# A change to a kernel

A Trainium2 kernel in raw Bass. Each change is traced through the code before it is run; then its result is given, and at the end why.

## The inputs

From the reference program:

~~~python
D_MODEL = 1024
BATCH = 1
SEQ = 512
DEPTH = 1
CHUNK = 64
HEAD_DIM = 64
N_HEADS_SB = 8
N_HEADS_CA = 8
D_SB = N_HEADS_SB * HEAD_DIM
D_CA = N_HEADS_CA * HEAD_DIM
D_MIX = D_SB + D_CA
QUERY_BLOCK = 128
LEFT_CHUNKS = 8
BAND = (LEFT_CHUNKS + 1) * CHUNK
REL_CLIP = 128
N_GROUPS = 4
EXPERTS_PER_GROUP = 8
TOP_K = 2
D_EXPERT = 256
LN_EPS = 1e-5
DEEPNORM_ALPHA = (2.0 * DEPTH) ** 0.25
DEEPNORM_BETA = (8.0 * DEPTH) ** -0.25
kernel_name = "hybrid_stickbreak_chunkrel_hmoe_deepnorm"
_drawn_inputs = setup_inputs
def setup_inputs(seed: int = 0) -> dict:
    key = jax.random.key(seed)
    ks = jax.random.split(key, 16)
    f32 = jnp.float32
    d = D_MODEL
    x = jax.random.normal(ks[0], (BATCH, SEQ, d), f32)
    w_in = jax.random.normal(ks[1], (DEPTH, d, 3 * D_SB + 3 * D_CA), f32) * d ** -0.5
    col_scale = jnp.concatenate([
        jnp.ones((2 * D_SB,), f32), jnp.full((D_SB,), DEEPNORM_BETA, f32),
        jnp.ones((2 * D_CA,), f32), jnp.full((D_CA,), DEEPNORM_BETA, f32)])
    w_in = w_in * col_scale
    w_out = jax.random.normal(ks[2], (DEPTH, D_MIX, d), f32) * D_MIX ** -0.5 * DEEPNORM_BETA
    rel_bias = jax.random.normal(ks[3], (DEPTH, N_HEADS_CA, 2 * REL_CLIP + 1), f32) * 0.1
    ln1_g = 1.0 + 0.01 * jax.random.normal(ks[4], (DEPTH, d), f32)
    ln1_b = 0.01 * jax.random.normal(ks[5], (DEPTH, d), f32)
    w_group = jax.random.normal(ks[6], (DEPTH, d, N_GROUPS), f32) * d ** -0.5
    b_group = 0.01 * jax.random.normal(ks[7], (DEPTH, N_GROUPS), f32)
    w_expert = jax.random.normal(ks[8], (DEPTH, N_GROUPS, d, EXPERTS_PER_GROUP), f32) * d ** -0.5
    b_expert = 0.01 * jax.random.normal(ks[9], (DEPTH, N_GROUPS, EXPERTS_PER_GROUP), f32)
    eshape = (DEPTH, N_GROUPS, EXPERTS_PER_GROUP)
    w_gate = jax.random.normal(ks[10], eshape + (d, D_EXPERT), f32) * d ** -0.5
    w_up = jax.random.normal(ks[11], eshape + (d, D_EXPERT), f32) * d ** -0.5 * DEEPNORM_BETA
    w_down = jax.random.normal(ks[12], eshape + (D_EXPERT, d), f32) * D_EXPERT ** -0.5 * DEEPNORM_BETA
    ln2_g = 1.0 + 0.01 * jax.random.normal(ks[13], (DEPTH, d), f32)
    ln2_b = 0.01 * jax.random.normal(ks[14], (DEPTH, d), f32)
    return {"x": x, "w_in": w_in, "w_out": w_out, "rel_bias": rel_bias,
            "ln1_g": ln1_g, "ln1_b": ln1_b, "w_group": w_group, "b_group": b_group,
            "w_expert": w_expert, "b_expert": b_expert, "w_gate": w_gate, "w_up": w_up,
            "w_down": w_down, "ln2_g": ln2_g, "ln2_b": ln2_b}
def setup_inputs(seed=0):
    import zlib
    import numpy as np
    out = dict(_drawn_inputs(seed))
    spreads = {}
    factors = {'rel_bias': 8.0,
     'ln1_g': 4.53,
     'ln1_b': 4.153,
     'b_group': 8.0,
     'b_expert': 8.0,
     'ln2_g': 5.481,
     'ln2_b': 5.744}
    for name, (base, spread) in spreads.items():
        noise = np.random.default_rng([zlib.crc32(name.encode()), seed]).standard_normal(out[name].shape)
        drawn = base * np.exp(spread * noise) if base else spread * noise
        out[name] = __import__('jax').numpy.asarray(drawn.astype(out[name].dtype))
    for name, factor in factors.items():
        out[name] = (out[name] * factor).astype(out[name].dtype)
    return out
~~~

## The kernel

This version passes the check below. Parts that the changes do not touch are left out, as marked.

~~~python
from contextlib import ExitStack
import concourse.bass as bass
from concourse import mybir
F32 = mybir.dt.float32
F32R = mybir.dt.float32r
BF16 = mybir.dt.bfloat16
I32 = mybir.dt.int32
ALU = mybir.AluOpType
ACT = mybir.ActivationFunctionType
AX = mybir.AxisListType
P = 128
NEG = -1e30
# ... lines 13 to 16 left out
def build(nc, x, w_in, w_out, rel_bias, ln1_g, ln1_b, w_group, b_group, w_expert, b_expert,
          w_gate, w_up, w_down, ln2_g, ln2_b, out):
    DEPTH, D, _ = w_in.shape
    S = x.shape[1]
    T = S // P
    KD = D // P
# ... lines 23 to 26 left out
    HEADS_CA = rel_bias.shape[1]
    REL = rel_bias.shape[2]
    CLIP = REL // 2
    G = w_group.shape[2]
    EG = w_expert.shape[3]
    E = G * EG
    F = w_gate.shape[4]
    FB = F // P
    ALPHA = (2.0 * DEPTH) ** 0.25
    SCALE = DH ** -0.5
    SLOTS = 64
# ... lines 38 to 53 left out
    with ExitStack() as ctx:
        base = (nc.sbuf_base + 63) // 64 * 64
        top = [base]
        def at(name, shape, dt, offset):
            return nc.alloc_sbuf_tensor_at(name, shape, dt, offset=offset)
# ... lines 59 to 62 left out
            return (n + 31) // 32 * 32
        def sb(name, shape, dt=F32):
            t = at(name, shape, dt, top[0])
            top[0] += size(shape, dt)
            return t
        def sem(name):
            return ctx.enter_context(nc.semaphore(name))
        hx = sb("hx", [P, T, D])
        gain_off = top[0]
        gain = sb("gain", [P, D])
# ... lines 73 to 78 stand in the diff
        nmean = sb("nmean", [P, 2 * T])
        row_sq = sb("row_sq", [P, 2 * T])
        std = sb("std", [P, 2 * T])
        rstd = sb("rstd", [P, 2 * T])
# ... lines 83 to 88 stand in the diff
        idx_get = sb("idx_get", [SLOTS, XES], I32)
        idx_put = sb("idx_put", [SLOTS, 2], I32)
        iota_i = sb("iota_i", [P, SLOTS], I32)
        iota_f = sb("iota_f", [P, SLOTS])
        iota_big = sb("iota_big", [P, EG])
        before = sb("before", [P, P], BF16)
        ones = sb("ones", [P, P], BF16)
        ids_i = sb("ids_i", [P, 2, T, 2], I32)
        ids_f = sb("ids_f", [P, 2, T, 2])
        ids_at = sb("ids_at", [P, 2 * T, 2, E])
        logit = sb("logit", [P, T, G + E])
        gmax = sb("gmax", [P, T])
        gdif = sb("gdif", [P, T, G])
        gexp = sb("gexp", [P, T, G])
# ... lines 103 to 107 left out
        gone = sb("gone", [P, T, G])
        picked = sb("picked", [P, T, G, EG])
# ... lines 110 to 121 left out
        ranked = at("ranked", [P, 2, T, E], F32, y_rows_off)
# ... lines 123 to 130 left out
        arena = (top[0] + 63) // 64 * 64
        top[0] = arena
# ... lines 133 to 135 left out
        bias = sb("bias", [P, HEADS_CA, S])
        turned = at("turned", [P, HEADS_CA, NEAR], F32, top[0])
# ... lines 138 to 147 left out
        mask_off = top[0]
# ... lines 149 to 151 left out
        arena_end = top[0] = max(top[0], arena + RING * SLOT + XES * D * 4 + 5 * 1024)
        at_rank = at("at_rank", [P, 2 * T, SLOTS], F32, y_rows_off + 1024)
        line = at("line", [HEADS_CA, LINE], F32, mask_off)
        rb = at("rb", [HEADS_CA, REL], F32, mask_off + 4096)
        assert top[0] <= nc.sbuf_usable_end, (top[0], nc.sbuf_usable_end)
        gate_w, up_w, down_w = [], [], []
        for r in range(RING):
            o = arena + r * SLOT
            gate_w.append(at(f"gate_w{r}", [P, KD, F], F32, o))
            up_w.append(at(f"up_w{r}", [P, KD, F], F32, o + KD * F * 4))
            down_w.append(at(f"down_w{r}", [P, FB, D], F32, o + 2 * KD * F * 4))
        last_slot = arena + (RING - 1) * SLOT
        gain2 = at("gain2", [P, D], F32, last_slot)
        shift2 = at("shift2", [P, D], F32, last_slot + D * 4)
        xe_off = arena + RING * SLOT
        xe = at("xe", [SLOTS, XES, D], F32, xe_off)
        top[0] = xe_off + XES * D * 4
        silu_g = sb("silu_g", [P, 2, F])
        hid = sb("hid", [SLOTS, 2, F])
        hidT = sb("hidT", [P, 2, FB, SLOTS])
        assert top[0] <= nc.sbuf_usable_end
        hT = at("hT", [P, KD, S], F32, arena_end - KD * S * 4)
        first_y = at("first_y", [P, T, D], F32, arena)
        second_y = at("second_y", [P, T, D], F32, arena + T * D * 4)
        bank = ctx.enter_context(nc.psum_tensor("bank", [P, 8, 512], F32))
        SC = bank[:, 0:2, :]
        TR = [bank[:, 2, :], bank[:, 3, :]]
        PQ, PK = bank[:, 4, :], bank[:, 5, :]
        PV = bank[:, 6, :]
        YT = bank[:, 7, :]
        XE = bank[:, 6, :].rearrange("p (c s) -> p c s", c=KD)
        GATE = [bank[0:SLOTS, 4 + i, 0:F] for i in range(2)]
        UP = [bank[SLOTS:2 * SLOTS, 4 + i, 0:F] for i in range(2)]
        HT = [bank[:, 2 + i, 0:FB * SLOTS].rearrange("p (b s) -> p b s", b=FB) for i in range(2)]
        DN = [[bank[j * SLOTS:(j + 1) * SLOTS, i, :] for j in range(2)] for i in range(2)]
# ... lines 187 to 197 left out
        s_sc = sem("s_sc")
        s_z = sem("s_z")
        s_fail = sem("s_fail"); s_masked = sem("s_masked"); s_scan = sem("s_scan"); s_one = sem("s_one")
        s_p = sem("s_p")
        s_mx = sem("s_mx"); s_nmx = sem("s_nmx"); s_inv = sem("s_inv")
        s_tr = [sem("s_tr0"), sem("s_tr1")]
        s_wT = [sem("s_wT0"), sem("s_wT1")]
        s_pv = [sem("s_pv0"), sem("s_pv1")]
        s_y = sem("s_y"); s_yt = sem("s_yt"); s_yTh = sem("s_yTh"); s_yTl = sem("s_yTl")
        s_mix = sem("s_mix")
# ... lines 208 to 213 stand in the diff
        s_onehot = sem("s_onehot"); s_rank = sem("s_rank"); s_passes = sem("s_passes")
        s_slots = sem("s_slots"); s_empty = sem("s_empty"); s_lower = sem("s_lower"); s_slotted = sem("s_slotted"); s_idx = sem("s_idx")
        s_xe0 = sem("s_xe0")
        s_gate_w = [sem(f"s_gate_w{r}") for r in range(RING)]
        s_up_w = [sem(f"s_up_w{r}") for r in range(RING)]
        s_down_w = [sem(f"s_down_w{r}") for r in range(RING)]
        s_gidx = sem("s_gidx"); s_pidx = sem("s_pidx")
        s_get = [sem(f"s_get{a}") for a in range(XES)]
        s_xeT = sem("s_xeT"); s_xeTs = sem("s_xeTs")
        s_gu = sem("s_gu"); s_silu = sem("s_silu"); s_prod = sem("s_prod")
# ... lines 224 to 227 left out
        s_scaled = sem("s_scaled")
# ... lines 229 to 249 left out
        def _(sp):
            for t in range(T):
                sp.dma_start(hx[:, t, :], x_v[:, t, :]).then_inc(s_x[t], 16)
# ... lines 253 to 258 left out
                src = bass.AP(w_in_v.tensor, w_in_v[:, n, 2 * D_SB:2 * D_SB + 1].offset,
                              [[3 * D, P], [3 * D_SB, 2], [1, D_SB]])
                sp.dma_start(raw[:, n % 2, :].rearrange("p (g j) -> p g j", g=2), src).then_inc(s_raw[n % 2], 16)
            for first_col, first_pair, pairs in ((0, 0, PAIRS_SB), (3 * D_SB, PAIRS_SB, PAIRS - PAIRS_SB)):
                with sp.Fori(0, pairs) as i:
                    for j in range(2):
                        chunk_free(FIRST_QK + 2 * first_pair + j + 2 * i)
                        sp.nop(nofuse=True)
                        src = w_in_v[:, :, ds(first_col + (1 - j) * D_SB + P * i, P)]
                        sp.dma_start(raw[:, j, :].rearrange("p (c m) -> p c m", c=KD), src).then_inc(s_raw[j], 16)
# ... lines 269 to 274 stand in the diff
                        sp.dma_start(w_route[:, :, 0:G], w_group[0].rearrange("(p c) g -> p c g", p=P)
                                     ).then_inc(s_rw, 16)
                        for g in range(G):
                            sp.dma_start(w_route[:, :, G + g * EG:G + (g + 1) * EG],
                                         w_expert[0, g].rearrange("(p c) e -> p c e", p=P)).then_inc(s_rw, 16)
            def expert_matrix(r, e, which):
                one = slice(e, e + 1) if isinstance(e, int) else ds(e, 1)
                if which == 0:
                    sp.dma_start(gate_w[r][:, :, :].rearrange("p c f -> p (c f)"),
                                 w_gate_v[:, one, :].rearrange("p e n -> p (e n)")).then_inc(s_gate_w[r], 16)
# ... lines 285 to 307 left out
            for t in range(T):
                sp.wait_ge(s_h, t + 1)
                sp.dma_start(h_v[:, t, :], hx[:, t, :]).then_inc(s_hst, 16)
# ... lines 311 to 331 left out
            sp.dma_start(gain2[:, :], everywhere(ln2_g[0], D)).then_inc(s_vec2, 16)
            sp.dma_start(shift2[:, :], everywhere(ln2_b[0], D)).then_inc(s_vec2, 16)
            sp.wait_ge(s_passes, 1)
            n_passes = sp.value_load(passes_i[0:1, 0:1], min_val=0, max_val=S // SLOTS)
# ... lines 336 to 347 left out
            for t in range(T):
                if t < T - 1:
                    sp.wait_ge(s_h, T + t + 1)
                else:
                    sp.wait_ge(s_last, 1)
                sp.dma_start(out_v[:, t, :], hx[:, t, :]).then_inc(s_out, 16)
            sp.wait_ge(s_out, 16 * T)
        @block.gpsimd
        def _(pool):
            pool.dma_start(rb[:, :], rel_bias[0]).then_inc(s_rb, 16)
            pool.memset(ident[:, :], 0.0).then_inc(s_ident, 1)
            pool.wait_ge(s_ident, 1)
            pool.affine_select(out=ident[:, :], in_=ident[:, :], compare_op=ALU.not_equal, fill=1.0, base=0,
# ... lines 361 to 366 stand in the diff
            pool.memset(eps[:, :], LN_EPS).then_inc(s_const, 1)
            pool.wait_ge(s_const, 5)
            pool.affine_select(out=before[:, :], in_=ones[:, :], compare_op=ALU.is_gt, fill=0.0, base=0,
                               pattern=[[1, P]], channel_multiplier=-1).then_inc(s_const, 1)
            pool.wait_ge(s_line, 2)
            pool.dma_start(line_dram, line[:, :]).then_inc(s_line_out, 16)
            pool.wait_ge(s_line_out, 16)
            pool.dma_start(turned[:, :, :], bass.AP(line_dram.tensor, 0, [[1, P], [LINE, HEADS_CA], [1, NEAR]])
                           ).then_inc(s_bias, 16)
# ... lines 376 to 386 left out
                    own = buf[:, b % 2, :, S - P:S]
                    pool.affine_select(out=own, in_=own, compare_op=ALU.is_gt, fill=none, base=0,
                                       pattern=[[0, 2], [-1, P]], channel_multiplier=1).then_inc(s_masked, 1)
            with pool.Fori(0, PAIRS_SB) as i:
                strictly_before(i, 0)
                strictly_before(i, 1)
                low_part(FIRST_QK + 4 + 2 * i, 0)
                strictly_before(i, 2)
                strictly_before(i, 3)
# ... lines 396 to 408 stand in the diff
            pool.wait_ge(s_idx, 1)
            pool.wait_ge(s_xe0, 1)
            def get(a, n, e):
                nc.gpsimd.tensor_copy(idx_get[:, a:a + 1], idx_all[:, 0, ds(e, 1)]).then_inc(s_gidx, 1)
                pool.wait_ge(s_gidx, n + 1)
                pool.nop(nofuse=True)
                pool.indirect_dma_start(
                    out=xe[:, a, :], out_offset=None, in_=h_dram,
                    in_offset=bass.IndirectOffsetOnAxis(ap=idx_get[:, a:a + 1], axis=0), bounds_check=S - 1,
                    oob_is_err=False).then_inc(s_get[a], 16)
            def put(q, n, e):
# ... lines 420 to 424 left out
                pool.indirect_dma_start(
                    out=y_dram, out_offset=bass.IndirectOffsetOnAxis(ap=idx_put[:, q:q + 1], axis=0),
                    in_=y_rows[0:SLOTS, q, :], in_offset=None, bounds_check=2 * S - 1,
# ... lines 428 to 452 left out
            n_passes = pool.value_load(passes_i[0:1, 0:1], min_val=0, max_val=S // SLOTS)
# ... lines 454 to 456 left out
                    pool.nop(nofuse=True)
                    with pool.Fori(0, E) as e:
                        n = E * ps + e
                        get(0, n, e)
                        put(0, n, e)
                        pool.wait_ge(s_put[0], 16 * n + (16 - 8 * E))
                        pool.nop(nofuse=True)
            with pool.Else():
                pool.nop(nofuse=True)
# ... lines 466 to 472 stand in the diff
            act.sem_inc(s_scan, CREDIT_SCAN)
            for h in range(2):
                act.sem_inc(s_tr[h], CREDIT_TR)
                act.sem_inc(s_wT[h], CREDIT_WT)
                act.sem_inc(s_pv[h], CREDIT_PV)
            act.sem_inc(s_y, 1)
            act.sem_inc(s_z, CREDIT_Z)
            act.sem_inc(s_yt, 1)
            act.sem_inc(s_yTl, 1)
            def high_part(n, slot, use, used=None):
# ... lines 483 to 486 left out
                nc.scalar.activation(w_hi[:, slot, :], raw[:, slot, :], ACT.Copy).then_inc(s_hi, 1)
            def turned_x(c):
                act.wait_ge(s_xT, c + 1)
                nc.scalar.activation(xT_hi[:, c, :], bank[:, c, :], ACT.Copy).then_inc(s_xTh, 1)
# ... lines 491 to 501 left out
            for b in (4, 0, 2, 6):
                nc.scalar.activation(values[:, b % 4, (b // 4) * D_SB:(b // 4 + 1) * D_SB], bank[:, b, :],
                                     ACT.Copy).then_inc(s_vout_a, 1)
                if b == 4:
                    high_part(FIRST_QK + 1, 1, FIRST_QK // 2, (s_vused, CHUNKS_V))
            def k_high(i):
# ... lines 508 to 510 left out
                for h in range(2):
                    for half in range(2):
                        ins = nc.scalar.activation(k_hi[half * DH:(half + 1) * DH, h, :],
                                                   PK[h * DH:(h + 1) * DH, :], ACT.Copy)
                    ins.then_inc(s_khi, 1)
            def q_high(i):
                act.wait_ge(s_pq, i + 1)
                for h in range(2):
                    own = slice(h * DH, (h + 1) * DH)
                    ins = nc.scalar.activation(q_both[own, h, :], PQ[own, :], ACT.Copy, scale=SCALE)
# ... lines 521 to 525 left out
            def weights_out(i, o, h=0):
# ... lines 527 to 529 left out
                nc.scalar.activation(wT[:, h, 0:W[b]], TR[h][:, 0:W[b]], ACT.Copy).then_inc(s_wT[h], 1)
            def stick_factors(i, o):
# ... lines 532 to 535 left out
                nc.scalar.activation(fail[:, b % 2, :, S - W[b]:S], SC[:, :, 0:W[b]], ACT.Sigmoid, scale=-1.0
# ... lines 537 to 539 left out
            def soft_weights(i, o):
                b, u = ORDER[o], unit(i, o)
                act.wait_ge(s_nmx, u - UNITS * PAIRS_SB + 1)
                for h in range(2):
                    z = Z[:, b % 2, h, 0:W[b]]
                    ins = nc.scalar.activation(z, z, ACT.Exp, bias=nnear[:, b % 2, h:h + 1],
# ... lines 546 to 582 left out
            nc.scalar.preload_act_table_set("exp_and_others")
            pair(PAIRS_SB, SOFT, STICK)
            with act.Fori(PAIRS_SB + 1, PAIRS - 1) as i:
                pair(i, SOFT, SOFT)
            pair(PAIRS - 1, SOFT, SOFT)
            weights_out(PAIRS - 1, 2)
            soft_weights(PAIRS - 1, 3)
            weights_out(PAIRS - 1, 3)
            for n in range(FIRST_OUT + 2, CHUNKS):
                high_part(n, n % 2, n // 2, (s_oused, n - 1 - FIRST_OUT))
# ... lines 593 to 604 stand in the diff
                nc.scalar.activation(std[:, n:n + 1], row_sq[:, n:n + 1], ACT.Sqrt, bias=eps[:, 0:1], scale=1.0 / D
                                     ).then_inc(s_sqrt, 1)
            def centre_and_root(first):
                for n in range(first, first + T):
                    centre(n)
                    root(n)
            centre_and_root(0)
            for t in range(T):
                act.wait_ge(s_hT, t + 1)
                nc.scalar.activation(hT[:, 0:KD // 2, t * P:(t + 1) * P],
                                     bank[:, 2 * t, :].rearrange("p (c s) -> p c s", c=KD // 2), ACT.Copy
                                     ).then_inc(s_hTe_act, 1)
            act.wait_ge(s_route, 3)
# ... lines 618 to 627 stand in the diff
                    act.wait_ge(s_prod, n - 1)
                nc.scalar.activation(silu_g[SLOTS:2 * SLOTS, q, :], GATE[q], ACT.Silu).then_inc(s_silu, 1)
            def first_half_out(q, n, put_uses):
                act.wait_ge(s_dn, n + 1)
                if not isinstance(n, int) or n >= 2:
                    act.wait_ge(s_put[q], 16 * put_uses)
                nc.scalar.activation(y_rows[0:SLOTS, q, 0:D // 2], DN[q][0], ACT.Copy).then_inc(s_ya, 1)
            def step(n, q, put_uses, more=True):
# ... lines 636 to 642 stand in the diff
            with act.Fori(1, EXPERT_ROUNDS) as rd:
                for r in range(RING):
                    step(rd * RING + r, r % 2, rd * (RING // 2) + r // 2)
            for n in range(RING * EXPERT_ROUNDS, E):
                step(n, n % 2, n // 2, more=n + 1 < E)
            act.wait_ge(s_passes, 1)
            n_passes = act.value_load(passes_i[0:1, 0:1], min_val=0, max_val=S // SLOTS)
            with act.If(n_passes > 1):
                with act.Fori(1, n_passes) as ps:
                    with act.Fori(0, E) as e:
# ... lines 653 to 659 left out
        def _(dve):
# ... lines 661 to 664 left out
            for c in range(KD):
                dve.wait_ge(s_xTh, c + 1)
                nc.vector.tensor_tensor(xT_lo[:, c, :], bank[:, c, :], xT_hi[:, c, :].bitcast(F32),
                                        ALU.subtract).then_inc(s_xTl, 1)
            dve.wait_ge(s_bias, 16)
            nc.vector.tensor_copy(bias[:, :, S - NEAR:], turned[:, :, ::-1]).then_inc(s_bmask, 1)
            nc.vector.tensor_copy(bias[:, :, 0:S - NEAR],
# ... lines 672 to 674 left out
            nc.vector.memset(bias[0:P // 2, :, S - P // 2:], NEG).then_inc(s_bmask, 1)
# ... lines 676 to 678 left out
            nc.vector.tensor_scalar(iota_big[:, :], iota_f[:, 0:EG], BIG, None, ALU.add).then_inc(s_bmask, 1)
# ... lines 680 to 682 left out
            for b in (5, 1, 3, 7):
                nc.vector.tensor_copy(values[:, b % 4, (b // 4) * D_SB:(b // 4 + 1) * D_SB], bank[:, b, :]
                                      ).then_inc(s_vout_d, 1)
            def q_out(i):
                dve.wait_ge(s_qhi, i + 1)
                for h in range(2):
                    own, other = slice(h * DH, (h + 1) * DH), slice((1 - h) * DH, (2 - h) * DH)
                    ins = nc.vector.scalar_tensor_tensor(out=q_both[other, h, :], in0=PQ[own, :], scalar=SCALE,
                                                         in1=q_both[own, h, :].bitcast(F32), op0=ALU.mult,
# ... lines 692 to 710 left out
            def stick_weights(i, o):
# ... lines 712 to 714 left out
                for h in range(2):
                    f = fail[:, b % 2, h, keys][:, ::-1]
                    ins = nc.vector.tensor_tensor_scan(f, f, f, 1.0, ALU.mult, ALU.min)
# ... lines 718 to 721 left out
                nc.vector.tensor_tensor(z, z, fail[:, b % 2, :, S - W[b] + 1:S + 1], ALU.mult).then_inc(s_p, 1)
            def y_out(i, kind):
# ... lines 724 to 728 left out
                else:
                    dve.wait_ge(s_inv, unit(i + 1, 0) - first_u)
                    nc.vector.tensor_tensor(y_pair[:, :, :].rearrange("p t (h d) -> p t h d", h=2),
                                            PV.rearrange("p (t h d) -> p t h d", t=T, h=2),
                                            pinv[:, :, :].unsqueeze(3).broadcast_to([P, T, 2, DH]),
                                            ALU.mult).then_inc(s_y, 1)
            def pair_out(i):
                dve.wait_ge(s_yt, i + 2)
                nc.vector.tensor_scalar(yT_hi[:, ds(i, 1), :].rearrange("p c s -> p (c s)"), YT, 1.0, None,
                                        ALU.mult).then_inc(s_yTh, 1)
# ... lines 739 to 744 left out
            def biased(i, o):
# ... lines 746 to 748 left out
                heads = bias[:, ds(2 * i - 2 * PAIRS_SB, 2), S - W[b]:]
                nc.vector.tensor_tensor(Z[:, b % 2, :, 0:W[b]], SC[:, :, 0:W[b]], heads, ALU.add).then_inc(s_z, 1)
            def maximum(i, o):
                b, u = ORDER[o], unit(i, o)
                dve.wait_ge(s_z, u + 1 + CREDIT_Z)
                nc.vector.tensor_reduce(near[:, b % 2, :], Z[:, b % 2, :, 0:W[b]], AX.X, ALU.max).then_inc(s_mx, 1)
                dve.wait_ge(s_mx, u - first_u + 1)
                nc.vector.tensor_scalar(nnear[:, b % 2, :], near[:, b % 2, :], -1.0, None, ALU.mult
                                        ).then_inc(s_nmx, 1)
            def inverse(i, o):
# ... lines 759 to 762 left out
                nc.vector.reciprocal(pinv[:, b, :], psumd[:, b % 2, :]).then_inc(s_inv, 1)
# ... lines 764 to 810 left out
            with dve.Fori(PAIRS_SB + 1, PAIRS - 1) as i:
                pair(i, SOFT, SOFT)
            pair(PAIRS - 1, SOFT, SOFT)
            weights_out(PAIRS - 1, 2)
            inverse(PAIRS - 1, 3)
            weights_out(PAIRS - 1, 3)
            y_out(PAIRS - 1, SOFT)
            pair_out(PAIRS - 1)
            def mean(n):
# ... lines 820 to 833 stand in the diff
                                               in1=bank[:, 2 * t:2 * t + 2, :].rearrange("p b n -> p (b n)"),
                                               op0=ALU.mult, op1=ALU.add, accum_out=row_sum[:, t:t + 1]
# ... lines 836 to 850 stand in the diff
            def then(ins):
                steps[0] += 1
                ins.then_inc(s_route, 1)
                dve.wait_ge(s_route, steps[0])
            def across(a, n):
                return a.unsqueeze(2).broadcast_to([P, T, n])
            def iota(n):
                return iota_f[:, 0:n].unsqueeze(1).broadcast_to([P, T, n])
            def first_max(values_, best, index, n):
                then(nc.vector.tensor_tensor(same[:, :, 0:n], values_, across(best, n), ALU.is_equal))
                then(nc.vector.scalar_tensor_tensor(
# ... lines 862 to 869 stand in the diff
            glog = logit[:, :, 0:G]
            then(nc.vector.tensor_reduce(gmax[:, :], glog, AX.X, ALU.max))
            then(nc.vector.tensor_tensor(gdif[:, :, :], glog, across(gmax[:, :], G), ALU.subtract))
            first_max(glog, gmax[:, :], gidx[:, :], G)
            then(nc.vector.tensor_tensor(gone[:, :, :], iota(G), across(gidx[:, :], G), ALU.is_equal))
            then(nc.vector.tensor_tensor(picked[:, :, :, :],
                                         logit[:, :, G:].rearrange("p t (g e) -> p t g e", g=G),
                                         gone[:, :, :].unsqueeze(3).broadcast_to([P, T, G, EG]), ALU.mult))
            then(nc.vector.tensor_reduce(elog[:, :, :], picked[:, :, :, :].rearrange("p t g e -> p t e g"),
                                         AX.X, ALU.add))
            then(nc.vector.tensor_reduce(emax[:, 0, :], elog[:, :, :], AX.X, ALU.max))
            first_max(elog[:, :, :], emax[:, 0, :], eidx[:, 0, :], EG)
            then(nc.vector.tensor_tensor(eone[:, :, :], iota(EG), across(eidx[:, 0, :], EG), ALU.is_equal))
            then(nc.vector.scalar_tensor_tensor(out=elog[:, :, :], in0=eone[:, :, :], scalar=NEG, in1=elog[:, :, :],
                                                op0=ALU.mult, op1=ALU.add))
            then(nc.vector.tensor_reduce(emax[:, 1, :], elog[:, :, :], AX.X, ALU.max))
            first_max(elog[:, :, :], emax[:, 1, :], eidx[:, 1, :], EG)
            nc.vector.tensor_tensor(edif[:, :], emax[:, 1, :], emax[:, 0, :], ALU.subtract).then_inc(s_eexp, 1)
            then(nc.vector.scalar_tensor_tensor(
                out=expert[:, :, :], in0=gidx[:, :].unsqueeze(1).broadcast_to([P, 2, T]), scalar=float(EG),
                in1=eidx[:, :, :], op0=ALU.mult, op1=ALU.add))
# ... lines 891 to 893 left out
            nc.vector.tensor_tensor(chosen_b[:, :, :], chosen[:, 0, :, :], chosen[:, 1, :, :], ALU.add
                                    ).then_inc(s_onehot, 1)
            then(nc.vector.tensor_tensor(
                ids_at[:, :, :, :],
                chosen[:, :, :, :].rearrange("p k t e -> p (k t) e").unsqueeze(2).broadcast_to([P, 2 * T, 2, E]),
                ids_f[:, :, :, :].rearrange("p k t c -> p (k t) c").unsqueeze(3).broadcast_to([P, 2 * T, 2, E]),
                ALU.mult))
            dve.wait_ge(s_rank, 1)
            RK = bank[:, 1, 0:T * E].rearrange("p (t e) -> p t e", t=T)
            for k in range(2):
                ins = nc.vector.tensor_tensor(ranked[:, k, :, :], chosen[:, k, :, :], RK, ALU.mult)
            then(ins)
            then(nc.vector.tensor_reduce(rank[:, :, :], ranked[:, :, :, :], AX.X, ALU.add))
            def fill_slots(ps):
                nc.vector.tensor_tensor(
                    at_rank[:, :, :], iota_f[:, :].unsqueeze(1).broadcast_to([P, 2 * T, SLOTS]),
                    rank[:, :, :].rearrange("p k t -> p (k t)").unsqueeze(2).broadcast_to([P, 2 * T, SLOTS]),
                    ALU.is_equal).then_inc(s_slots, 1)
                dve.wait_ge(s_slotted, ps + 1)
                found = bank[0:SLOTS, 7, 0:2 * E].rearrange("p (c e) -> p c e", c=2)
                nc.vector.tensor_scalar(empty[:, :, :], found, 0.0, float(FAR), ALU.is_equal, ALU.mult
                                        ).then_inc(s_empty, 1)
                dve.wait_ge(s_empty, ps + 1)
                nc.vector.scalar_tensor_tensor(out=idx_all[:, :, :], in0=found, scalar=-1.0, in1=empty[:, :, :],
                                               op0=ALU.add, op1=ALU.add).then_inc(s_idx, 1)
            fill_slots(0)
            then(nc.vector.tensor_reduce(count_f[:, :], bank[:, 2, 0:E], AX.X, ALU.max))
            then(nc.vector.tensor_scalar(count_i[:, :], count_f[:, :], float(SLOTS - 1), None, ALU.add))
            nc.vector.tensor_single_scalar(passes_i[:, :], count_i[:, :], SLOTS.bit_length() - 1,
                                           ALU.logical_shift_right).then_inc(s_passes, 1)
            dve.wait_ge(s_gexp, 1)
            then(nc.vector.tensor_reduce(gsum[:, :], gexp[:, :, :], AX.X, ALU.add))
            then(nc.vector.reciprocal(gprob[:, :], gsum[:, :]))
            dve.wait_ge(s_eexp, 2)
            then(nc.vector.tensor_scalar(esum[:, :], eexp[:, :], 1.0, None, ALU.add))
            then(nc.vector.reciprocal(einv[:, :], esum[:, :]))
            then(nc.vector.tensor_tensor(gate[:, 0, :], einv[:, :], gprob[:, :], ALU.mult))
            then(nc.vector.tensor_tensor(gate[:, 1, :], eexp[:, :], gate[:, 0, :], ALU.mult))
# ... lines 932 to 938 stand in the diff
            def product(q, n):
                dve.wait_ge(s_silu, n + 1)
                if not isinstance(n, int) or n >= 2:
                    dve.wait_ge(s_hidT, n - 1)
                nc.vector.tensor_tensor(hid[:, q, :], silu_g[SLOTS:2 * SLOTS, q, :], UP[q], ALU.mult
                                        ).then_inc(s_prod, 1)
            def turned_out(q, n):
                dve.wait_ge(s_hidT, n + 1)
                if not isinstance(n, int) or n >= 2:
                    dve.wait_ge(s_dn, n - 1)
                nc.vector.tensor_copy(hidT[:, q, :, :], HT[q]).then_inc(s_hid, 1)
            def second_half_out(q, n, put_uses):
# ... lines 951 to 953 left out
                nc.vector.tensor_copy(y_rows[0:SLOTS, q, D // 2:], DN[q][1]).then_inc(s_yd, 1)
            def expert_step(n, q, put_uses, left=2):
                if left >= 2:
                    step(q, n + 2)
                if left >= 1:
                    product(1 - q, n + 1)
                second_half_out(q, n, put_uses)
                if left >= 1:
                    turned_out(1 - q, n + 1)
            step(0, 0)
# ... lines 964 to 971 stand in the diff
            for n in range(RING * EXPERT_ROUNDS, E):
                expert_step(n, n % 2, n // 2, left=E - 1 - n)
            n_passes = dve.value_load(passes_i[0:1, 0:1], min_val=0, max_val=S // SLOTS)
            with dve.If(n_passes > 1):
                with dve.Fori(1, n_passes) as ps:
                    dve.wait_ge(s_put[0], 16 * E * ps + (-8 * E))
                    dve.wait_ge(s_put[1], 16 * (E // 2))
                    nc.vector.tensor_scalar(rank[:, :, :], rank[:, :, :], float(-SLOTS), None, ALU.add
                                            ).then_inc(s_lower, 1)
                    dve.wait_ge(s_lower, ps)
                    fill_slots(ps)
                    with dve.Fori(0, E) as e:
                        n = E * ps + e
                        step(0, n)
                        product(0, n)
                        turned_out(0, n)
                        second_half_out(0, n, n + (-E // 2))
            with dve.Else():
# ... lines 990 to 995 stand in the diff
                                               in1=hx[:, t, :], op0=ALU.mult, op1=ALU.add).then_inc(s_res1, 1)
            add_first(0)
            for t in range(T):
                n = T + t
                dve.wait_ge(s_res1, t + 1)
                nc.vector.scalar_tensor_tensor(out=hx[:, t, :], in0=second_y[:, t, :], scalar=gate[:, 1, t:t + 1],
                                               in1=hx[:, t, :], op0=ALU.mult, op1=ALU.add,
                                               accum_out=row_sum[:, n:n + 1]).then_inc(s_res, 1)
                mean(n)
# ... lines 1005 to 1013 stand in the diff
            pe.wait_ge(s_ident, 2)
            for c in range(KD):
                for t in range(T):
                    if c == 0:
                        pe.wait_ge(s_x[t], 16)
                    mm = nc.tensor.transpose(bank[:, c, t * P:(t + 1) * P], hx[:, t, c * P:(c + 1) * P], ident[:, :])
                mm.then_inc(s_xT, 1)
            def split_products(dst, a_hi, a_lo, b_hi, b_lo, start, stop):
                nc.tensor.matmul(dst, a_hi, b_hi, start=start, stop=False)
                nc.tensor.matmul(dst, a_lo, b_hi, start=False, stop=False)
                return nc.tensor.matmul(dst, a_hi, b_lo, start=False, stop=stop)
            for c in range(KD):
                pe.wait_ge(s_lo, c + 1)
                for g in range(2):
                    for t in range(T):
# ... lines 1029 to 1032 left out
                        mm = split_products(bank[:, 4 * g + t, :], xT_hi[:, c, a], xT_lo[:, c, a],
# ... lines 1034 to 1101 left out
            def out_products(t, c):
                for j in range(2):
                    a = slice(t * P, (t + 1) * P)
                    n = slice(j * 512, (j + 1) * 512)
                    mm = split_products(bank[:, 2 * t + j, :], yT_hi[:, c, a], yT_lo[:, c, a],
# ... lines 1107 to 1169 left out
                if c < KD - 1:
                    mm.then_inc(s_oused, 1)
            def turn_h(t):
                pe.wait_ge(s_h, t + 1)
                for c in range(KD):
                    mm = nc.tensor.transpose(bank[:, 2 * t + c // 4, c % 4 * P:(c % 4 + 1) * P], hx[:, t, c::KD],
                                             ident[:, :])
                mm.then_inc(s_hT, 1)
            def route(t):
                pe.wait_ge(s_hTe_act, t + 1)
# ... lines 1180 to 1190 stand in the diff
            pe.wait_ge(s_const, 6)
            for t in range(T):
                for j in range(t + 1):
                    nc.tensor.matmul(bank[:, 1, t * E:(t + 1) * E], before[:, :] if j == t else ones[:, :],
                                     chosen_b[:, j, :], start=(j == 0), stop=(j == t))
            for t in range(T):
                mm = nc.tensor.matmul(bank[:, 2, 0:E], ones[:, :], chosen_b[:, t, :], start=(t == 0),
                                      stop=(t == T - 1))
            mm.then_inc(s_rank, 1)
            def slots(ps):
                pe.wait_ge(s_slots, ps + 1)
                for j in range(2 * T):
                    mm = nc.tensor.matmul(bank[0:SLOTS, 7, 0:2 * E], at_rank[:, j, :],
# ... lines 1204 to 1207 left out
            def turn_x(a, n, use):
                pe.wait_ge(s_get[a], 16 * use + 16)
                if not isinstance(n, int) or n > 0:
                    pe.wait_ge(s_xeTs, n)
                    pe.nop(nofuse=True)
                for c in range(KD):
                    mm = nc.tensor.transpose(XE[:, c, :], xe[:, a, c::KD], ident[0:SLOTS, 0:SLOTS])
                mm.then_inc(s_xeT, 1)
            def gate_up(q, n, r, use):
                pe.wait_ge(s_gate_w[r], 16 * use + 16)
                pe.wait_ge(s_up_w[r], 16 * use + 16)
                pe.wait_ge(s_xeTs, n + 1)
                if not isinstance(n, int) or n >= 2:
                    pe.wait_ge(s_prod, n - 1)
                for c in range(KD):
                    nc.tensor.matmul(GATE[q], xeT[:, q, c, :], gate_w[r][:, c, :], start=(c == 0), stop=(c == KD - 1))
                    mm = nc.tensor.matmul(UP[q], xeT[:, q, c, :], up_w[r][:, c, :], start=(c == 0),
                                          stop=(c == KD - 1))
                mm.then_inc(s_gu, 1)
            def turn_hidden(q, n):
# ... lines 1228 to 1231 left out
                for b in range(FB):
                    mm = nc.tensor.transpose(HT[q][:, b, :], hid[:, q, b * P:(b + 1) * P], ident[0:SLOTS, 0:SLOTS])
# ... lines 1234 to 1265 left out
            n_passes = pe.value_load(passes_i[0:1, 0:1], min_val=0, max_val=S // SLOTS)
# ... lines 1267 to 1277 left out
_INS = ["x", "w_in", "w_out", "rel_bias", "ln1_g", "ln1_b", "w_group", "b_group", "w_expert", "b_expert",
# ... lines 1279 to 1292 left out
~~~

## The check

Each version is built for the chip and then run in the instruction-level simulator with its race detector on. The run must end, and the outputs must be finite and agree with the reference within bounds. A version can fail by a data race, a semaphore race, a deadlock, NaN or inf, wrong values, a read of memory that it has not written, or a refusal by the build. The simulator fills memory that was never written with NaN and refuses most reads of bytes that still belong to an earlier tile. The race detector takes semaphore waits and drains, with what follows from them, as order. Queue order serves between TensorE's matmuls and transposes, except in the row-tile case below; on another engine it does not order a compute instruction's write after an earlier compute instruction's read, whatever the distance. It also counts as data races, when nothing orders them, two engines on one PSUM bank and 32-partition quadrant, reads included; two matmuls from different row tiles of one tiling mode into one bank and quadrant; and two Pool instructions in which different Q7 cores both read or both write the same 16 partitions, the cores being counted from each operand's start partition. A wait on an engine's compute instruction covers its earlier compute instructions. Most reads of SBUF or PSUM bytes last written under another tensor's name are refused, padding included.

## Change 1, to the kernel above

~~~diff
--- before.py
+++ after.py
@@ -73,6 +73,10 @@
         shift = sb("shift", [P, D])
         w_route = sb("w_route", [P, KD, G + E])
         b_route = sb("b_route", [P, G + E])
+        w_gained = sb("w_gained", [P, KD, G + E])
+        shift_dot = sb("shift_dot", [P, G + E])
+        gain_T = sb("gain_T", [P, KD])
+        shift_T = sb("shift_T", [P, KD])
         ident = sb("ident", [P, P])
         eps = sb("eps", [P, 1])
         row_sum = sb("row_sum", [P, 2 * T])
@@ -83,6 +87,8 @@
         y_rows_off = top[0]
         y_rows = sb("y_rows", [P, 2, D])
         squares = at("squares", [P, 2, D], F32, y_rows_off)
+        shifted_w = at("shifted_w", [P, KD, G + E], F32, top[0])
+        ones_f = at("ones_f", [P, P], F32, top[0] + 2048)
         xeT = sb("xeT", [P, 2, KD, SLOTS])
         idx_all = sb("idx_all", [SLOTS, 2, E], I32)
         empty = sb("empty", [SLOTS, 2, E])
@@ -208,6 +214,7 @@
         s_vec = sem("s_vec"); s_vec2 = sem("s_vec2")
         s_res = sem("s_res"); s_mean = sem("s_mean"); s_centred = sem("s_centred"); s_sq = sem("s_sq")
         s_sqrt = sem("s_sqrt"); s_rstd = sem("s_rstd"); s_gain = sem("s_gain"); s_h = sem("s_h")
+        s_gained = sem("s_gained"); s_dot = sem("s_dot"); s_broute = sem("s_broute"); s_xg = sem("s_xg"); s_norm2 = sem("s_norm2"); s_alpha = sem("s_alpha")
         s_hst = sem("s_hst"); s_hT = sem("s_hT"); s_hTe_act = sem("s_hTe_act"); s_hTe_dve = sem("s_hTe_dve"); s_logit = sem("s_logit")
         s_rw = sem("s_rw"); s_last = sem("s_last")
         s_route = sem("s_route"); s_gexp = sem("s_gexp"); s_eexp = sem("s_eexp")
@@ -269,6 +276,8 @@
                 if first_pair == 0:
                     sp.dma_start(gain[:, :], everywhere(ln1_g[0], D)).then_inc(s_vec, 16)
                     sp.dma_start(shift[:, :], everywhere(ln1_b[0], D)).then_inc(s_vec, 16)
+                    sp.dma_start(gain_T[:, :], ln1_g[0].rearrange("(p c) -> p c", p=P)).then_inc(s_rw, 16)
+                    sp.dma_start(shift_T[:, :], ln1_b[0].rearrange("(p c) -> p c", p=P)).then_inc(s_rw, 16)
                     sp.dma_start(b_route[:, 0:G], everywhere(b_group[0], G)).then_inc(s_rw, 16)
                     sp.dma_start(b_route[:, G:], everywhere(b_expert[0], E)).then_inc(s_rw, 16)
                     with nc.allow_non_contiguous_dma(reason="router weights, once, short rows"):
@@ -361,6 +370,7 @@
                                pattern=[[-1, P]], channel_multiplier=1).then_inc(s_ident, 1)
             pool.memset(fail[:, :, :, S:], 1.0).then_inc(s_one, 1)
             pool.memset(ones[:, :], 1.0).then_inc(s_const, 1)
+            pool.memset(ones_f[:, :], 1.0).then_inc(s_dot, 1)
             pool.iota(iota_i[:, :], pattern=[[1, SLOTS]], base=0, channel_multiplier=0).then_inc(s_const, 1)
             pool.iota(ids_i[:, :, :, 0], pattern=[[0, 2], [P, T]], base=1, channel_multiplier=1).then_inc(s_const, 1)
             pool.iota(ids_i[:, :, :, 1], pattern=[[S, 2], [P, T]], base=1, channel_multiplier=1).then_inc(s_const, 1)
@@ -396,13 +406,6 @@
                 low_part(FIRST_QK + 5 + 2 * i, 1)
             for n in range(FIRST_QK + 4 + 2 * PAIRS_SB, CHUNKS):
                 low_part(n, n % 2)
-            def shifted(n, vector=shift):
-                t = n % T
-                pool.wait_ge(s_gain, n + 1)
-                nc.gpsimd.tensor_tensor(hx[:, t, :], hx[:, t, :], vector[:, :], ALU.add).then_inc(s_h, 1)
-            pool.wait_ge(s_vec, 32)
-            for n in range(T):
-                shifted(n)
             pool.wait_ge(s_logit, T)
             pool.memset(xe[:, :, :], 0.0).then_inc(s_xe0, 1)
             pool.wait_ge(s_hst, 16 * T)
@@ -466,7 +469,9 @@
             pool.sem_inc(s_all, 1)
             pool.wait_ge(s_vec2, 32)
             for n in range(T, 2 * T - 1):
-                shifted(n, shift2)
+                t = n % T
+                pool.wait_ge(s_gain, t + 1)
+                nc.gpsimd.tensor_tensor(hx[:, t, :], hx[:, t, :], shift2[:, :], ALU.add).then_inc(s_h, 1)
         @block.scalar
         def _(act):
             nc.scalar.preload_act_table_set("sigmoid_and_others")
@@ -593,12 +598,9 @@
             def centre(n):
                 t = n % T
                 act.wait_ge(s_mean, n + 1)
-                nc.scalar.activation(hx[:, t, :], hx[:, t, :], ACT.Identity, bias=nmean[:, n:n + 1]
-                                     ).then_inc(s_centred, 1)
-                act.wait_ge(s_centred, n + 1)
                 if n % T >= 2:
                     act.wait_ge(s_sq, n - 1)
-                nc.scalar.activation(squares[:, t % 2, :], hx[:, t, :], ACT.Square,
+                nc.scalar.activation(squares[:, t % 2, :], hx[:, t, :], ACT.Square, bias=nmean[:, n:n + 1],
                                      accum_out=row_sq[:, n:n + 1]).then_inc(s_sq, 1)
             def root(n):
                 act.wait_ge(s_sq, n + 1)
@@ -618,10 +620,6 @@
             nc.scalar.activation(gexp[:, :, :], gdif[:, :, :], ACT.Exp).then_inc(s_gexp, 1)
             act.wait_ge(s_eexp, 1)
             nc.scalar.activation(eexp[:, :], edif[:, :], ACT.Exp).then_inc(s_eexp, 1)
-            act.wait_ge(s_hst, 16 * T)
-            act.wait_ge(s_hT, T)
-            for t in range(T):
-                nc.scalar.activation(hx[:, t, :], hx[:, t, :], ACT.Copy, scale=ALPHA).then_inc(s_scaled, 1)
             def silu(q, n):
                 act.wait_ge(s_gu, n + 1)
                 if not isinstance(n, int) or n >= 2:
@@ -636,7 +634,6 @@
                 if more:
                     silu(1 - q, n + 1)
                 first_half_out(q, n, put_uses)
-            act.wait_ge(s_scaled, T)
             silu(0, 0)
             for n in range(RING):
                 step(n, n % 2, n // 2)
@@ -820,14 +817,24 @@
                 dve.wait_ge(s_res, n + 1)
                 nc.vector.tensor_scalar(nmean[:, n:n + 1], row_sum[:, n:n + 1], -1.0 / D, None, ALU.mult
                                         ).then_inc(s_mean, 1)
-            def scaled(n, vector=gain):
-                t = n % T
+            def reciprocal(n):
                 dve.wait_ge(s_sqrt, n + 1)
                 nc.vector.reciprocal(rstd[:, n:n + 1], std[:, n:n + 1]).then_inc(s_rstd, 1)
                 dve.wait_ge(s_rstd, n + 1)
-                nc.vector.scalar_tensor_tensor(out=hx[:, t, :], in0=hx[:, t, :], scalar=rstd[:, n:n + 1],
-                                               in1=vector[:, :], op0=ALU.mult, op1=ALU.mult).then_inc(s_gain, 1)
-            dve.wait_ge(s_vec, 32)
+            def normalised(t):
+                reciprocal(t)
+                nc.vector.tensor_scalar(hx[:, t, :], hx[:, t, :], nmean[:, t:t + 1], rstd[:, t:t + 1],
+                                        ALU.add, ALU.mult).then_inc(s_h, 1)
+            dve.wait_ge(s_rw, 16 * (5 + G))
+            nc.vector.tensor_tensor(w_gained[:, :, :], w_route[:, :, :],
+                                    gain_T[:, :].unsqueeze(2).broadcast_to([P, KD, G + E]), ALU.mult
+                                    ).then_inc(s_gained, 1)
+            nc.vector.tensor_tensor(shifted_w[:, :, :], w_route[:, :, :],
+                                    shift_T[:, :].unsqueeze(2).broadcast_to([P, KD, G + E]), ALU.mult
+                                    ).then_inc(s_gained, 1)
+            dve.wait_ge(s_gained, 2)
+            nc.vector.tensor_reduce(shift_dot[:, :], shifted_w[:, :, :].rearrange("p c n -> p n c"), AX.X, ALU.add
+                                    ).then_inc(s_gained, 1)
             for t in range(T):
                 dve.wait_ge(s_mix, t + 1)
                 nc.vector.scalar_tensor_tensor(out=hx[:, t, :], in0=hx[:, t, :], scalar=ALPHA,
@@ -836,15 +843,15 @@
                                                ).then_inc(s_res, 1)
                 mean(t)
                 if t >= 2:
-                    scaled(t - 2)
+                    normalised(t - 2)
             def half_hT(t):
                 dve.wait_ge(s_hT, t + 1)
                 nc.vector.tensor_copy(hT[:, KD // 2:, t * P:(t + 1) * P],
                                       bank[:, 2 * t + 1, :].rearrange("p (c s) -> p c s", c=KD // 2)
                                       ).then_inc(s_hTe_dve, 1)
-            scaled(T - 2)
+            normalised(T - 2)
             half_hT(0)
-            scaled(T - 1)
+            normalised(T - 1)
             for t in range(1, T):
                 half_hT(t)
             steps = [0]
@@ -862,8 +869,11 @@
                     out=cand[:, :, 0:n], in0=same[:, :, 0:n], scalar=-BIG,
                     in1=iota_big[:, 0:n].unsqueeze(1).broadcast_to([P, T, n]), op0=ALU.mult, op1=ALU.add))
                 then(nc.vector.tensor_reduce(index, cand[:, :, 0:n], AX.X, ALU.min))
+            dve.wait_ge(s_dot, 2)
+            nc.vector.tensor_tensor(b_route[:, :], b_route[:, :], bank[:, 1, 0:G + E], ALU.add
+                                    ).then_inc(s_broute, 1)
+            dve.wait_ge(s_broute, 1)
             dve.wait_ge(s_logit, T)
-            dve.wait_ge(s_rw, 16 * (3 + G))
             LG = bank[:, 0, 0:T * (G + E)].rearrange("p (t n) -> p t n", t=T)
             then(nc.vector.tensor_tensor(logit[:, :, :], LG, b_route[:, :].unsqueeze(1).broadcast_to([P, T, G + E]),
                                          ALU.add))
@@ -932,7 +942,12 @@
             def step(q, n):
                 dve.wait_ge(s_xeT, n + 1)
                 wait_gu(n)
-                nc.vector.tensor_copy(xeT[:, q, :, :], XE).then_inc(s_xeTs, 1)
+                nc.vector.tensor_tensor(xeT[:, q, :, :], XE, gain_T[:, :].unsqueeze(2).broadcast_to([P, KD, SLOTS]),
+                                        ALU.mult).then_inc(s_xg, 1)
+                dve.wait_ge(s_xg, n + 1)
+                nc.vector.tensor_tensor(xeT[:, q, :, :], xeT[:, q, :, :],
+                                        shift_T[:, :].unsqueeze(2).broadcast_to([P, KD, SLOTS]), ALU.add
+                                        ).then_inc(s_xeTs, 1)
             def wait_gu(n):
                 if not isinstance(n, int) or n >= 2:
                     dve.wait_ge(s_gu, n - 1)
@@ -964,8 +979,19 @@
             step(1, 1)
             product(0, 0)
             turned_out(0, 0)
+            dve.wait_ge(s_vec, 32)
+            dve.wait_ge(s_hst, 16 * T)
+            dve.wait_ge(s_hT, T)
+            def scaled_rows(t):
+                nc.vector.scalar_tensor_tensor(out=hx[:, t, :], in0=hx[:, t, :], scalar=ALPHA, in1=gain[:, :],
+                                               op0=ALU.mult, op1=ALU.mult).then_inc(s_alpha, 1)
+                dve.wait_ge(s_alpha, t + 1)
+                nc.vector.scalar_tensor_tensor(out=hx[:, t, :], in0=shift[:, :], scalar=ALPHA, in1=hx[:, t, :],
+                                               op0=ALU.mult, op1=ALU.add).then_inc(s_scaled, 1)
             for n in range(RING):
                 expert_step(n, n % 2, n // 2)
+                if 1 <= n <= T:
+                    scaled_rows(n - 1)
             with dve.Fori(1, EXPERT_ROUNDS) as rd:
                 for r in range(RING):
                     expert_step(rd * RING + r, r % 2, rd * (RING // 2) + r // 2)
@@ -990,6 +1016,13 @@
                 dve.nop(nofuse=True)
             dve.wait_ge(s_scaled, T)
             dve.wait_ge(s_vec2, 32)
+            def gained(n):
+                t = n % T
+                reciprocal(n)
+                nc.vector.tensor_scalar(hx[:, t, :], hx[:, t, :], nmean[:, n:n + 1], rstd[:, n:n + 1],
+                                        ALU.add, ALU.mult).then_inc(s_norm2, 1)
+                dve.wait_ge(s_norm2, t + 1)
+                nc.vector.tensor_tensor(hx[:, t, :], hx[:, t, :], gain2[:, :], ALU.mult).then_inc(s_gain, 1)
             def add_first(t):
                 dve.wait_ge(s_first[t], 32)
                 nc.vector.scalar_tensor_tensor(out=hx[:, t, :], in0=first_y[:, t, :], scalar=gate[:, 0, t:t + 1],
@@ -1005,9 +1038,9 @@
                 if t + 1 < T:
                     add_first(t + 1)
                 if t >= 1:
-                    scaled(n - 1, gain2)
-            scaled(2 * T - 1, gain2)
-            dve.wait_ge(s_gain, 2 * T)
+                    gained(n - 1)
+            gained(2 * T - 1)
+            dve.wait_ge(s_gain, T)
             nc.vector.tensor_tensor(hx[:, T - 1, :], hx[:, T - 1, :], shift2[:, :], ALU.add).then_inc(s_last, 1)
         @block.tensor
         def _(pe):
@@ -1180,11 +1213,15 @@
                 pe.wait_ge(s_hTe_dve, t + 1)
                 for c in range(KD):
                     mm = nc.tensor.matmul(bank[:, 0, t * (G + E):(t + 1) * (G + E)], hT[:, c, t * P:(t + 1) * P],
-                                          w_route[:, c, :], start=(c == 0), stop=(c == KD - 1))
+                                          w_gained[:, c, :], start=(c == 0), stop=(c == KD - 1))
                 mm.then_inc(s_logit, 1)
-            pe.wait_ge(s_rw, 16 * (3 + G))
+            pe.wait_ge(s_gained, 3)
+            pe.wait_ge(s_dot, 1)
             for t in range(T):
                 turn_h(t)
+            pe.wait_ge(s_hTe_dve, 1)
+            nc.tensor.matmul(bank[:, 1, 0:G + E], ones_f[:, :], shift_dot[:, :], start=True,
+                             stop=True).then_inc(s_dot, 1)
             for t in range(T):
                 route(t)
             pe.wait_ge(s_onehot, 1)
~~~

### Trace

1. Hunks in order.
- New SBUF `w_gained`, `shift_dot`, `gain_T`, `shift_T`.
- `shifted_w` at `top[0]`, `ones_f` at `top[0] + 2048`; both alias `xeT`, allocated next.
- Semaphores `s_gained`, `s_dot`, `s_broute`, `s_xg`, `s_norm2`, `s_alpha`.
- SP: two more DMAs on `s_rw` into `gain_T`, `shift_T`.
- Pool: memset `ones_f`, `s_dot` +1.
- Pool: LN1 `shifted` removed, with waits on `s_vec`, `s_gain`.
- Pool: LN2 shift inline, waits `s_gain >= t + 1`.
- ACT `centre`: no write of `hx`; Square takes `bias=nmean`; `s_centred` gone.
- ACT: ALPHA scaling removed, with waits `s_hst`, `s_hT`, `s_scaled`.
- DVE: `normalised` increments `s_h`; `w_gained`, `shifted_w`, `shift_dot`; `s_rw` wait 16·(5+G).
- DVE: `b_route += bank[:, 1, 0:36]`.
- DVE `step`: gain and shift on `xeT`, via `s_xg`.
- DVE `scaled_rows`, `gained`, final wait `s_gain >= T`.
- PE: `route` uses `w_gained`; new matmul into bank 1.

2. Sizes: T = 4, KD = 8, G = 4, E = 32, G+E = 36. New space per partition: 1152 + 160 + 32 + 32 = 1376 bytes. The total cannot be formed, since most of lines 133 to 151 are left out. `shifted_w` covers 1152 bytes from the start of `xeT`, `ones_f` bytes 2048 to 2559, and `xeT` has 2·8·64·4 = 4096 bytes. The aliases do not overlap each other.

3. `s_rw`: before, 2 bias + 1 + G DMAs = 3+G. Now 5+G = 9 DMAs, 144, the full count DVE waits for. PE dropped its own `s_rw` wait; it now reads `w_gained` behind `s_gained >= 3`, which follows DVE's wait. The new DMAs move 8 contiguous floats per partition, `(p c)`, matching `w_route`'s layout and the transposes `hx[:, t, c::KD]` (partition p, chunk c is column p·8 + c).

4. Does any read meet bytes written under another name? `shifted_w` is written by DVE, then read after `dve.wait_ge(s_gained, 2)`. `ones_f` is written by Pool and read by PE after `pe.wait_ge(s_dot, 1)`. `xeT` slot 1 (bytes 2048 to 4095) is overwritten in `step(1, 1)`, after DVE has waited `s_dot >= 2`, so PE's read of `ones_f` is complete. Slot 0 is overwritten after DVE's waits on later DVE semaphores (`s_res`, `s_route`), which cover the reduce that read `shifted_w`. Each `step` writes the whole slot before reading it.

5. `s_dot`: Pool gives 1, PE waits for 1, PE's matmul gives 2, DVE waits for 2. PE's increment can only follow Pool's, so each wait has a single meeting increment.

6. Bank 1. `turn_h(0)` writes banks 0 and 1 (c // 4). ACT reads bank 0, DVE `half_hT(0)` reads bank 1. The new matmul waits `s_hTe_dve >= 1`, which closes DVE's read. The earlier DVE read of banks 0 and 1 in the mix residual precedes `s_res` → `s_h` → `turn_h`. While DVE adds `bank[:, 1, 0:36]`, PE's `route` writes bank 0 and ACT reads banks 2, 4, 6: different banks. The next PE write to bank 1, the rank matmuls, follows `pe.wait_ge(s_onehot, 1)`, a later DVE instruction that covers the add. `start=True` clears bits of bank 1 only, so the `route` groups in bank 0 are untouched. Operands: fp32 [128,128] by [128,36]; the DVE add has one PSUM input.

7. Can DVE and PE block each other? DVE order: `normalised(0)`, `(1)` inside the loop, `normalised(2)`, `half_hT(0)`, `normalised(3)`, `half_hT(1..3)`. `half_hT(0)` needs `s_hT >= 1`, from `turn_h(0)`, which needs `s_h >= 1` and `s_gained >= 3`, both earlier on DVE. `turn_h(3)` needs `s_h >= 4`, given after `half_hT(0)`. The matmul then follows and `s_dot` reaches 2 without needing anything later on DVE. No cycle forms.

8. LN1 ordering. ACT `centre(n)` waits `s_mean >= n+1`; `mean(n)` waited `s_res`, so `hx` and `nmean` are ready. Does DVE overwrite `hx[:, t]` while Square reads it? `reciprocal(t)` waits `s_sqrt >= t+1`; `root` waited `s_sq >= n+1`. That chain closes it, and also orders DVE's read of `nmean` through `s_mean`. `rstd` is closed by `dve.wait_ge(s_rstd, n + 1)`. Both pointer scalars are fp32. `s_h` now takes 1 to 4 from DVE in queue order, and 5 to 7 from Pool later.

9. LN1 values. Square gives (x − mean)², as before. `hx` holds z, the normalised row. Logits: z·(g∘W) + Σ_p Σ_c b·W + bias, which equals (z∘g + b)·W + bias; the ones matmul sums `shift_dot` over partitions into every row. `h_dram` holds z; `step` applies g and b in the transposed layout. Empty slots of `xe` now give nonzero rows, but their put indices carry `FAR` and fall to `bounds_check` with the same `idx_all`; the put's remaining arguments are left out.

10. Removed Pool waits. The `memset(xe)` still waits `s_logit >= T`, which lies downstream of all four `s_h`. Pool's `s_vec` wait moves to DVE before `scaled_rows`, the only printed reader of `gain` and `shift`. `gain_off` is recorded; no printed line uses it.

11. Removed ACT waits. `s_hst` and `s_hT` guarded the `hx` write, and DVE now takes both before `scaled_rows`. ACT's first expert write is `silu_g`, inside `hT`'s span only if it lies within 16 KiB of `arena_end`, which the 5 KiB margin suggests it does. `silu(0, 0)` waits `s_gu >= 1`, a PE matmul after every `route`, so PE's reads of `hT` are complete. ACT's `y_rows` write over `squares`, `ranked`, `at_rank` follows `s_dn`, itself downstream of `s_idx` through the gather.

12. `step`: `s_xg` and `s_xeTs` each rise once per call, n = 0, 1, then n+2 per `expert_step` up to 31; extra passes continue at n = 32·ps + e. `wait_ge(s_xg, n + 1)` matches on every trip. `s_xeTs` from the second instruction covers the XE read of the first, so `turn_x`'s wait still frees bank 6.

13. `scaled_rows` runs for n = 1 to 4 of `range(RING)`. Is RING at least 5? Its definition is left out. `put_uses = rd * (RING // 2) + r // 2` needs an even RING; a slot is 24 KiB, so six slots take 144 KiB and eight would not fit beside `hx` and `xe`. With RING = 6 `s_scaled` reaches 4; with 4 or less `dve.wait_ge(s_scaled, T)` would never pass. The printed lines allow either. Inside, `s_alpha >= t+1` orders the two writes; the result is α·z·g + α·b = α·h. The first write follows PE's and the DMA's reads by the waits of step 11.

14. LN2. `s_gain` is now incremented only in `gained`: n = 4 gives 1, n = 7 gives 4. Pool waits t+1 = 1, 2, 3 for n = 4, 5, 6; DVE waits 4 for the last row. `s_norm2 >= t+1` matches one increment per call. `reciprocal(n)` waits `s_sqrt` and `s_rstd` at 5 to 8, continuing LN1's 1 to 4. `gained(n - 1)` writes row t−1 after ACT's Square by the chain of step 8. SP's waits `s_h >= 5, 6, 7` match Pool's increments.

15. No printed line yields a fault. The riskiest new access is the matmul into bank 1, closed before by `pe.wait_ge(s_hTe_dve, 1)` and after by `dve.wait_ge(s_dot, 2)` and `s_onehot`; next are the aliases under `xeT`, closed in step 4. The open points are the value of RING, the SBUF total and rounding that could flip a routing choice. The forecast is that the version passes.

Verdict before the run: it passes the check (chance of passing: 77 in 100).

### Result

The version passed the check.

## Why change 1 passed

A near version failed with a data race:

~~~text
PsumBankConflict: PSUM bank conflict (core 0): DVE READ(bank) and the earlier PE WRITE(bank) both use PSUM bank 0, partitions 0-31, and nothing orders them: the earlier instruction is PE instruction #1323 and engine DVE is only synchronized with PE instructions through #1313.
Prior Instruction I-4214 :  PE Matmult out=[dt.float32@bank_set+36:[[4096, 128], [1, 36]]] in=[dt.float32@w_gained_54_set+36:[[288, 128], [1, 36]], dt.float32@hT_158_set+640:[[4096, 128], [1, 128]]] start_tensor_calc=False stop_tensor_calc=False tile_size=(128, 128) tile_position=(0, 0) 
[cut]
~~~

From that version to this one:

~~~diff
--- before.py
+++ after.py
@@ -871,5 +871,5 @@
                 then(nc.vector.tensor_reduce(index, cand[:, :, 0:n], AX.X, ALU.min))
             dve.wait_ge(s_dot, 2)
-            nc.vector.tensor_tensor(b_route[:, :], b_route[:, :], bank[:, 0, T * (G + E):(T + 1) * (G + E)], ALU.add
+            nc.vector.tensor_tensor(b_route[:, :], b_route[:, :], bank[:, 1, 0:G + E], ALU.add
                                     ).then_inc(s_broute, 1)
             dve.wait_ge(s_broute, 1)
@@ -1220,6 +1220,6 @@
             for t in range(T):
                 turn_h(t)
-            pe.wait_ge(s_hTe_act, 1)
-            nc.tensor.matmul(bank[:, 0, T * (G + E):(T + 1) * (G + E)], ones_f[:, :], shift_dot[:, :], start=True,
+            pe.wait_ge(s_hTe_dve, 1)
+            nc.tensor.matmul(bank[:, 1, 0:G + E], ones_f[:, :], shift_dot[:, :], start=True,
                              stop=True).then_inc(s_dot, 1)
             for t in range(T):
~~~

The delicate place is the PSUM home of the new `ones_f` × `shift_dot` matmul. DVE reads it after `dve.wait_ge(s_dot, 2)` but before `dve.wait_ge(s_logit, T)`, while PE is still running `route` into bank 0. The rule comes from the Trainium skill, "PSUM — Partial Sum Buffer": two engines on one bank and quadrant collide even on disjoint columns. The message agrees.

The near version used bank 0, columns 144 to 179, disjoint from the logits in 0 to 143. The write named, I-4214, is `route(1)` at c = 1: output +36, `w_gained` +36, `hT` +640 = 512 + 128. The read is likely the `b_route` add. DVE is synchronized only through #1313, likely the `s_dot` matmul: eight matmuls of `route(0)` and two of `route(1)` lead to #1323.

The passing version uses `bank[:, 1, 0:G + E]`, which `route` does not write. `pe.wait_ge(s_hTe_dve, 1)` puts the matmul after `half_hT(0)`, the bank's previous reader; the near version waited on `s_hTe_act` because ACT reads bank 0. The next PE write to bank 1, the rank matmuls, follows `pe.wait_ge(s_onehot, 1)`, incremented by a later DVE instruction. Behaviour on the chip: not run.

The trace in hindsight. The forecast was right. Step 6 decided it: it checked which banks other engines touch during the `b_route` add, found `route` in bank 0 and the add in bank 1, and named `s_hTe_dve` and `s_onehot` as closing waits; steps 5 and 15 give the `s_dot` wait. 

Resting on left-out lines or a guess: step 2 (SBUF total), step 9 (the put's remaining arguments), step 10 (users of `gain_off`), step 11 (position of `silu_g` against `hT`), step 13 (RING). The result settles that the build fits, that RING is at least 5 since `s_scaled` reached 4, and that the outputs stay within bounds for these inputs.

To carry over. When a new matmul result is placed in spare columns of PSUM, list every other access to that bank between the write and the read, TensorE's own later matmuls included: two engines on disjoint columns of one bank and quadrant still collide when nothing orders them. After choosing a bank, check that the matmul waits on that bank's previous reader.
